# A change to a kernel

A Trainium2 kernel in raw Bass. Each change is traced through the code before it is run; then its result is given, and at the end why.

## The inputs

From the reference program:

~~~python
D_MODEL = 1024
BATCH = 1
SEQ = 256
DEPTH = 1
DEC_BATCH = 8
DEC_SEQ = 1
PAST_LEN = 2048
PAGE_SIZE = 128
HEAD_DIM = 64
ATTN_WIDTH = D_MODEL // 2
ATTN_HEADS = ATTN_WIDTH // HEAD_DIM
IDX_HEADS = 8
IDX_DIM = 64
TOPK_MAX = 256
Q_BLOCK = 128
POOL_WIDTH = D_MODEL - ATTN_WIDTH
POOL_WINDOWS = (2, 4, 8, 16)
POOL_GROUPS = len(POOL_WINDOWS)
POOL_CG = POOL_WIDTH // POOL_GROUPS
POOL_MAX = max(POOL_WINDOWS)
MIX_WIDTH = ATTN_WIDTH + POOL_WIDTH
IN_SPLITS = (ATTN_WIDTH, HEAD_DIM, HEAD_DIM, POOL_WIDTH, IDX_HEADS * IDX_DIM, IDX_DIM, IDX_HEADS)
IN_WIDTH = sum(IN_SPLITS)
N_MEM = 256
MEM_HEADS = 4
MEM_HEAD_DIM = D_MODEL // 8
N_EXPERTS = 32
TOP_K = 4
D_FF = D_MODEL
SWIGLU_LIMIT = 7.0
SWIGLU_ALPHA = 1.702
ROPE_THETA = 10000.0
EPS = 1e-6
NEG = -1e30
kernel_name = 'hymba_dsa_pool_moe_decode_step'
~~~

The reference program's inputs, by name, type and shape:

~~~text
x_prompt: float32 [1, 256, 1024]
x_sample: float32 [8, 1, 1024]
mem_prompt: float32 [1, 256, 1024]
cache_k: float32 [1, 160, 128, 64]
cache_v: float32 [1, 160, 128, 64]
cache_idx_k: float32 [1, 160, 128, 64]
state_pool: float32 [1, 8, 15, 512]
cache_mem_k: float32 [1, 8, 256, 4, 128]
cache_mem_v: float32 [1, 8, 256, 4, 128]
page_table: int32 [8, 16]
norm_mix: float32 [1, 1024]
w_in: float32 [1, 1024, 1736]
pool_w: float32 [1, 4, 128, 128]
pool_scale: float32 [1, 512]
w_o: float32 [1, 1024, 1024]
norm_mem: float32 [1, 1024]
w_mq: float32 [1, 1024, 4, 128]
w_mk: float32 [1, 1024, 4, 128]
w_mv: float32 [1, 1024, 4, 128]
w_mo: float32 [1, 4, 128, 1024]
norm_ffn: float32 [1, 1024]
router_w: float32 [1, 1024, 32]
router_b: float32 [1, 32]
w_up: float32 [1, 32, 1024, 2048]
b_up: float32 [1, 32, 2048]
w_down: float32 [1, 32, 1024, 1024]
b_down: float32 [1, 32, 1024]
norm_final: float32 [1024]
~~~

## The kernel

This version passes the check below. Parts that the changes do not touch are left out, as marked.

~~~python
from contextlib import ExitStack
import numpy as np
import concourse.bass as bass
from concourse import mybir
ALU = mybir.AluOpType
ACT = mybir.ActivationFunctionType
F32 = mybir.dt.float32
BF16 = mybir.dt.bfloat16
I32 = mybir.dt.int32
AX = mybir.AxisListType
P = 128
D = 1024
KD = D // P
# ... lines 14 to 17 left out
HD = 64
# ... lines 19 to 24 left out
NPG = PAST // PAGE
NKEY = PAST + 1
# ... lines 27 to 29 left out
NM = 256
MH = 4
# ... lines 32 to 45 left out
def shape_constants():
# ... lines 47 to 67 left out
    i = p % 16
    shift = np.zeros((P, 9), np.int64)
    for n, s in enumerate(ROUNDS):
        shift[:, n] = i << s
    below = 0x80000000 + ((i - 7) << ROUNDS[0]) - 1
    shift[:, 0] = np.where(i < 8, i << ROUNDS[0], np.where(i < 15, below, 0xFF7FFFFF))
    steps = shift.astype(np.uint32).view(np.float32)
    steps[:, 8] = i + 1
    c["steps"] = steps
    b4, j = p // 32, p % 32
    row_head, row_sample = j % 16, 4 * (j // 16) + b4
    ew = np.zeros((P, P))
    for h in range(8):
        ew[64 + h, row_head == 8 + h] = 1
    c["head_of_row"] = ew
    mb = np.zeros((P, 8))
    ws = np.zeros((P, P))
    eb = np.zeros((P, P))
    for q in range(P):
        mb[q, row_sample[q]] = 1
        if row_head[q] >= 8:
            ws[q, p // 16 == row_sample[q]] = 1
        else:
            eb[row_sample[q] * 16, q] = -BIG
    c["sample_of_row"] = mb
    c["score_rows"] = ws
    c["spread_rows"] = eb
    c["iota64"] = np.tile(np.arange(SLOTS), (P, 1))
    c["before"] = (p[:, None] < p[None, :])
    c["experts"] = np.tile(np.arange(NE), (P, MAX_J - 1))
    c["bases"] = np.tile(np.repeat(np.arange(1, MAX_J) * SLOTS, NE), (P, 1))
    c["item_no"] = (p - (NE - 1))[:, None]
    quota = np.full((P, 3), float(TOPE))
    quota[TS:, 2] = -1000.0
    c["quota"] = quota
    c["first_items"] = np.where(p < NE, p, 0)[:, None]
    c["fold32"] = (p[:, None] % 32 == np.arange(NE)[None, :])
    c["part32"] = np.tile((p % 32)[:, None], (1, SLOTS))
    dg = np.zeros((P, TS, TS))
    dg[:, np.arange(TS), np.arange(TS)] = 1
    c["diag8"] = dg
    return {n: np.ascontiguousarray((v if v.dtype == np.float32 else v.astype(np.float32)).reshape(P, -1))
            for n, v in c.items()}
GROUPS = {
    "first": ["ident", "swap", "cos", "sin", "invcnt", "state_window", "block16", "steps", "head_of_row",
              "sample_of_row", "diag8"],
    "causal": ["causal0", "causal1"],
    "rows": ["score_rows"],
    "spread": ["spread_rows"],
    "late": ["iota64", "before", "experts", "bases", "item_no", "first_items", "part32", "fold32",
             "quota"],
}
def const_layout():
    c = shape_constants()
    where, width = {}, {}
    for g, names in GROUPS.items():
        off = 0
        for n in names:
            where[n] = (g, off, c[n].shape[1])
            off += c[n].shape[1]
        width[g] = off
    return where, width
def psum_jobs():
    js = [("xT", k) for k in range(KD)]
    js += [("z", m) for m in Z_FIRST] + [("rs",)]
    js += [("z", 1), ("sw", 13), ("sw", 9), ("kin",), ("wr",)] + [("kt", i) for i in range(4)]
    js += [("z", 2), ("sw", 10), ("sw", 11)] + [("kt", i) for i in range(4, 8)]
    js += [("z", 3), ("sw", 12), ("sw", 4), ("sw", 0), ("kvn",), ("z", 5), ("sw", 1), ("sw", 2), ("sw", 3)]
    js += [("kt", i) for i in range(8, 12)] + [("is", 0, g, o) for g in range(2) for o in range(2)]
    js += [("z", 6)] + [("kt", i) for i in range(12, 16)] + [("is", 1, g, o) for g in range(2) for o in range(2)]
    js += [("z", 7), ("z", 8)]
    js += [("sl", 0)] + [("kt", i) for i in range(16, 24)]
    js += [("sl", 1), ("sc", 0)] + [("kt", i) for i in range(24, 32)]
    js += [("sl", 2)] + [("lg", 0, g, o) for g in range(2) for o in range(2)]
    js += [("sc", 1), ("sl", 3), ("sc", 2), ("sln",), ("sc", 3), ("scn",)]
    js += [("vt", i) for i in range(5)] + [("cnt", 0)]
    js += [("st",)] + [("vt", i) for i in range(5, 10)] + [("cnt", 1)]
    js += [("lg", 1, 0, o) for o in range(2)] + [("vt", i) for i in range(10, 14)] + [("cnt", 2)]
    js += [("lg", 1, 1, o) for o in range(2)] + [("vt", 14), ("vt", 15), ("un",)]
    js += [("memT", k) for k in range(0, KD, 2)] + [("cnt", 3)]
# ... lines 148 to 155 stand in the diff
    js += [("ckT", i) for i in range(2, 16)]
    js += [("mq", 0), ("mq", 1), ("mq", 2), ("ml", 0, 0), ("mq", 3), ("ml", 1, 0), ("ml", 0, 1), ("ml", 1, 1)]
    js += [("sml",)]
    js += [("mpT", t, m) for t in range(2) for m in range(2)]
    js += [("smT",)]
    js += [("mpv", 0), ("mpv", 1), ("smv", 0), ("smv", 1), ("mpv", 2), ("omt", 0), ("omt", 1), ("mpv", 3)]
    js += [("mo", 0), ("mo", 1), ("rq",)] + [("mo", m) for m in range(2, KD)]
    js += [("ss", 3)]
    js += [("rl",)]
    js += [("xr", r, g) for g in range(2) for r in range(3)]
    js += [("pos",)]
    return js
def build(nc, ins, outs, consts, ybuf):
    (x_prompt, x_sample, mem_prompt, cache_k, cache_v, cache_idx_k, state_pool, cache_mem_k, cache_mem_v,
     page_table, norm_mix, w_in, pool_w, pool_scale, w_o, norm_mem, w_mq, w_mk, w_mv, w_mo, norm_ffn,
     router_w, router_b, w_up, b_up, w_down, b_down, norm_final) = ins
    (y_prompt, y_sample, new_k_p, new_v_p, new_idx_k_p, new_pool_p, new_mem_k_p, new_mem_v_p,
     new_k_s, new_v_s, new_idx_k_s, new_pool_s) = outs
    with ExitStack() as ctx:
        sems = {}
        def S(name):
            if name not in sems:
                sems[name] = ctx.enter_context(nc.semaphore(name))
            return sems[name]
        SHIFT = 8
        NMISC = 16344
        mem = ctx.enter_context(nc.sbuf_tensor("mem", [P, 18 * UNIT + NMISC], F32))
        def at(off, *dims):
            n = int(np.prod(dims))
            v = mem[:, off:off + n]
            names = "abcd"[:len(dims)]
            if len(dims) > 1:
                v = v.rearrange("p (" + " ".join(names) + ") -> p " + " ".join(names),
                                **{names[i]: dims[i] for i in range(1, len(dims))})
            return v
        def home(u):
            return u * UNIT + (SHIFT if u >= 4 else 0)
        def unit(u, *dims):
            return at(home(u), *dims)
        top = [18 * UNIT + SHIFT]
        def misc(*dims):
            off = top[0]
            top[0] += int(np.prod(dims))
            assert top[0] <= 18 * UNIT + NMISC, top[0] - 18 * UNIT
            return at(off, *dims)
        xnT_off = top[0]
        xnT = misc(KD, NT)
        cum_s = at(xnT_off, NKEY)
        qiT_off = top[0]
        mixT = misc(KD, NT)
        qiT = at(qiT_off, 4, NT)
        where, width = const_layout()
        group_at = {"first": top[0], "causal": home(12) + 2048, "rows": home(3) + IN_W,
                    "spread": home(3) + IN_W + P}
        misc(width["first"])
        def const(name, *dims):
            g, a, n = where[name]
            v = at(group_at[g] + a, n)
            if dims:
                v = v.rearrange("p (a b) -> p a b", b=dims[-1])
            return v
        ident = const("ident")
        hT = misc(KD, NT)
        qT_off = top[0]
        qT = misc(4, NT)
        drop = at(qT_off, 1026).bitcast(BF16)
        qmT = qT
        kvT = misc(NT)
        kiT = misc(NT)
        k2 = misc(TP)
        ki2 = misc(TP)
        UT_off = top[0]
        UT = misc(4, 16 + NT)
        temp_off = top[0]
        temp = misc(4, NT)
        mknat = at(temp_off, 2, 512)
        u12 = home(12)
        relu_t = at(u12, 2, 512)
        acc = at(u12 + 1024, 2, TP)
        work = at(u12 + 1536, TP)
        eqb = at(u12 + 1792, TP)
# ... lines 237 to 261 left out
        pnew = misc(P)
# ... lines 263 to 268 left out
        mkT = at(home(12), MH, NM)
        mv = at(home(12) + 1024, 2, 512)
# ... lines 271 to 273 left out
        w_mv_lo, w_mv_hi = unit(6, 4, 512), unit(7, 4, 512)
# ... lines 275 to 289 left out
        spT = at(NKEY, NPG, P)
        spo = at(0, 2, HD)
# ... lines 292 to 367 left out
        def result(eng, *job):
            n = number[job]
            eng.wait_ge(S(f"filled{bank_of(n)}"), n // 8 + 1)
            return banks[bank_of(n)]
# ... lines 372 to 405 left out
        def store_memory(pool):
# ... lines 407 to 411 left out
            wait_drained(pool, "mv", 0)
            wait_drained(pool, "mv", 1)
            for t in range(2):
                pool.dma_start(new_mem_v_p[0, 0, t * P:(t + 1) * P].rearrange("m h e -> m (h e)"), mv[:, t, :]
                               ).then_inc(S("stored_small"), 16)
        @block.sync
        def _(sp):
# ... lines 419 to 455 left out
            wait_filled(sp, "pv", 1)
            load(w_o_sb[:, 0:6, :], w_o_rows[:, 0:6, :], "w_o_in")
            wait_filled(sp, "spv")
            load(w_mq_sb, w_mq[0].rearrange("(k p) h e -> p k (h e)", p=P), "w_mq_in")
            load(at(group_at["late"], width["late"]), consts["late"], "late_tables_in")
            wait_filled(sp, "spo")
# ... lines 462 to 610 left out
        def _(pe):
# ... lines 612 to 772 left out
            sample_score(2)
            b = take(pe, "sln")
            for s in range(2):
                for b4 in range(4):
                    n = 4 * s + b4
                    ins = pe.matmul(b[32 * b4:32 * b4 + 32, 0:1], QB[:, n, :], KN[:, n:n + 1],
                                    start=(s == 0), stop=(s == 1), skip_group_check=True)
            ins.then_inc(filled("sln"), 1)
            sample_score(3)
            b = take(pe, "scn")
            pe.wait_ge(S("relu_s"), 5)
            done(pe.matmul(b[:, 0:1], WS, RL[:, 0, 0:1], start=True, stop=True), "scn")
            for i in range(5):
                turn_values(i)
            count(0)
            b = take(pe, "st")
            pe.wait_ge(S("state_in"), 16)
            for g in range(4):
                ins = pe.matmul(b[:, g * TS:(g + 1) * TS], stn[0:120, g * P:(g + 1) * P],
                                const("state_window", 4, TS)[0:120, g, :], start=True, stop=True)
            done(ins, "st")
            for i in range(5, 10):
                turn_values(i)
            count(1)
            head_products("lg", qT, kvT, k2, 1, (0,))
            for i in range(10, 14):
                turn_values(i)
            count(2)
            head_products("lg", qT, kvT, k2, 1, (1,))
            for i in range(14, 16):
                turn_values(i)
            b = take(pe, "un")
            pe.wait_ge(S("u_scaled"), 1)
            for g in range(4):
                ins = pe.transpose(b[0:23, g * P:(g + 1) * P], UT[:, g, 16 + 241:16 + 264], ident)
            done(ins, "un")
            pe.wait_ge(S("mem_in"), 16)
            for k in range(0, KD, 2):
                b = take(pe, "memT", k)
                for j in range(2):
                    for t in range(2):
                        ins = pe.transpose(b[:, j * 256 + t * P:j * 256 + (t + 1) * P],
                                           mem_nat[:, t, (k + j) * P:(k + j + 1) * P], ident)
                done(ins, "memT", k)
            count(3)
            def turn_probs(t, kt, g):
                b = take(pe, "pT", t, kt, g)
                pe.wait_ge(S("prob_p_ready"), t + 1)
                for i in range(4):
                    ins = pe.transpose(b[:, i * P:(i + 1) * P], prob[t][:, 4 * g + i, kt * P:(kt + 1) * P], ident)
                done(ins, "pT", t, kt, g)
            def memory_product(tag, t, w, lo=0, hi=KD):
                b = take(pe, tag, t) if lo == 0 else banks[bank_of(number[tag, t])]
                for k in range(lo, hi):
                    ins = pe.matmul(b[:, :], memT[:, k, t * P:(t + 1) * P], w[k // 4][:, k % 4, :],
                                    start=(k == 0), stop=(k == KD - 1))
                if hi == KD:
                    done(ins, tag, t)
            pe.wait_ge(S("w_mk_lo_in"), 16)
            for k in range(0, KD, 2):
                wait_drained(pe, "memT", k)
            for t in range(2):
                memory_product("mk", t, (w_mk_lo, w_mk_hi), 0, 4)
                count(4 + 2 * t)
                pe.wait_ge(S("w_mk_hi_in"), 16)
                memory_product("mk", t, (w_mk_lo, w_mk_hi), 4, KD)
                count(5 + 2 * t)
            b = take(pe, "ge")
            pe.wait_ge(S("row_count"), 1)
            done(pe.matmul(b[:, 0:1], const("block16"), small[:, 13:14], start=True, stop=True), "ge")
            pe.wait_ge(S("pooled_ready"), 4)
            pe.wait_ge(S("pooled_s"), 4)
            pe.wait_ge(S("pool_w_in"), 16)
            for g in range(4):
                b = take(pe, "pw", g)
                done(pe.matmul(b[:, 0:NT], pw_sb[:, g, :], pooled[:, g, :], start=True, stop=True), "pw", g)
            for g in range(2):
                turn_probs(0, 0, g)
            pe.wait_ge(S("w_mv_in"), 16)
            memory_product("mv", 0, (w_mv_lo, w_mv_hi))
# ... lines 853 to 859 stand in the diff
                b = take(pe, "mb", c)
                done(pe.matmul(b[:, :], spread, drop[:, c * 512:(c + 1) * 512], start=True, stop=True), "mb", c)
            b = take(pe, "mbn")
            done(pe.matmul(b[:, 0:1], spread, drop[:, PAST:NKEY], start=True, stop=True), "mbn")
            for t in range(2):
                b = take(pe, "pv", t)
                for kt in range(t + 1):
                    for g in range(2):
                        wait_drained(pe, "pT", t, kt, g)
                for pair in range(4):
                    for kt in range(t + 1):
                        for o in range(2):
                            ins = pe.matmul(b[64 * o:64 * o + 64, pair * P:(pair + 1) * P], kvn[:, kt, 64:128],
# ... lines 873 to 879 stand in the diff
                b = take(pe, "mkT", g)
                for i in range(2):
                    for t in range(2):
                        h = 2 * g + i
# ... lines 884 to 889 stand in the diff
                for i in range(4):
                    ins = pe.transpose(b[:, i * P:(i + 1) * P], LG[:, (4 * g + i) * P:(4 * g + i + 1) * P], ident)
                done(ins, "spT", g)
            b = take(pe, "spn")
            done(pe.transpose(b[0:1, 0:P], LG[:, PAST:NKEY], ident), "spn")
            b = take(pe, "spv")
            for i in range(16):
                wait_drained(pe, "vt", i)
            for g in range(4):
                wait_drained(pe, "spT", g)
            wait_drained(pe, "spn")
            pe.wait_ge(S("vflat_in"), 16)
            values = V2.rearrange("p (s b g) d -> p s b g d", s=2, b=4)
            newest = vflat[0:1, :].rearrange("p (s b d) -> p s b d", s=2, b=4)
            for pg in range(NPG):
                for b4 in range(4):
                    pe.matmul(b[32 * b4:32 * b4 + 32, 0:2 * HD], spT[:, pg, 32 * b4:32 * b4 + 32], values[:, :, b4, pg, :],
                              start=(pg == 0), stop=False, skip_group_check=True)
            for b4 in range(4):
                ins = pe.matmul(b[32 * b4:32 * b4 + 32, 0:2 * HD], pnew[0:1, 32 * b4:32 * b4 + 32], newest[:, :, b4, :],
                                start=False, stop=True, skip_group_check=True)
            done(ins, "spv")
            b = take(pe, "spo")
            wait_drained(pe, "spv")
            for s in range(2):
                ins = pe.transpose(b[0:HD, s * P:(s + 1) * P], spo[:, s, :], ident)
            done(ins, "spo")
            wait_drained(pe, "spo")
            wait_drained(pe, "pv", 0)
            wait_drained(pe, "pv", 1)
            for g in range(4):
                wait_drained(pe, "pw", g)
            pe.wait_ge(S("w_o_in"), 32)
            for m in range(KD):
                b = take(pe, "wo", m)
                for k in range(KD):
                    ins = pe.matmul(b[:, 0:NT], w_o_sb[:, k, m * P:(m + 1) * P], mixT[:, k, :],
                                    start=(k == 0), stop=(k == KD - 1))
                done(ins, "wo", m)
            def turn_cached(i):
                b = take(pe, "ckT", i)
                n = i // 2
                for j in range(2):
                    h = 2 * (i % 2) + j
                    for t in range(2):
                        ins = pe.transpose(b[:, j * NM + t * P:j * NM + (t + 1) * P],
                                           km_raw[:, n, t, h * P:(h + 1) * P], ident)
                done(ins, "ckT", i)
            def memory_query(h):
                b = take(pe, "mq", h)
                for k in range(KD):
                    pe.wait_ge(S("xn_ready"), KD + k + 1)
                    ins = pe.matmul(b[:, 0:NT], w_mq_sb[:, k, h * P:(h + 1) * P], xnT[:, k, :],
                                    start=(k == 0), stop=(k == KD - 1))
                done(ins, "mq", h)
            def memory_logits(t, g):
                b = take(pe, "ml", t, g)
                wait_drained(pe, "mkT", g)
                for i in range(2):
                    h = 2 * g + i
                    wait_drained(pe, "mq", h)
                    ins = pe.matmul(b[:, i * NM:(i + 1) * NM], qmT[:, h, t * P:(t + 1) * P], mkT[:, h, :],
                                    start=True, stop=True)
                done(ins, "ml", t, g)
            pe.wait_ge(S("km_in"), 16)
            for i in range(2):
                turn_cached(i)
            sum_squares(2)
            for i in range(2, 16):
                turn_cached(i)
            pe.wait_ge(S("w_mq_in"), 16)
            for h in range(3):
                memory_query(h)
            memory_logits(0, 0)
            memory_query(3)
            memory_logits(1, 0)
            memory_logits(0, 1)
            memory_logits(1, 1)
            b = take(pe, "sml")
            pe.wait_ge(S("qmz_ready"), MH)
            for i in range(16):
                wait_drained(pe, "ckT", i)
            for n in range(TS):
                for h in range(MH):
                    ins = pe.matmul(b[32 * h:32 * h + 32, 0:NM], QMZ[:, h, n, :], KmT[:, n, h, :],
                                    start=(n == 0), stop=(n == TS - 1), skip_group_check=True)
            done(ins, "sml")
            for t in range(2):
                for m in range(2):
                    b = take(pe, "mpT", t, m)
                    pe.wait_ge(S("mprob_ready"), t + 3)
                    for h in range(MH):
                        ins = pe.transpose(b[:, h * P:(h + 1) * P], mprob[:, t, h * NM + m * P:h * NM + (m + 1) * P],
                                           ident)
                    done(ins, "mpT", t, m)
            b = take(pe, "smT")
            pe.wait_ge(S("smp_ready"), 1)
            for m in range(2):
                ins = pe.transpose(b[:, m * P:(m + 1) * P], smp[:, m * P:(m + 1) * P], ident)
            done(ins, "smT")
            def memory_values(h):
                b = take(pe, "mpv", h)
                for t in range(2):
                    for m in range(2):
                        wait_drained(pe, "mpT", t, m)
                for m in range(2):
                    ins = pe.matmul(b[:, 0:TP], mv[:, m, h * P:(h + 1) * P], mprobT[:, m, h, :],
# ... lines 997 to 1287 left out
        def _(act):
            def copy(out, in_, *job):
                ins = act.activation(out, in_, ACT.Copy)
                if job:
                    ins.then_inc(drained(*job), 1)
                return ins
# ... lines 1294 to 1319 left out
            def keep_z(m):
                b = result(act, "z", m)
                if m == 13:
                    copy(kiT[0:72, :], b[0:72, 0:NT], "z", m)
                elif m == 4:
                    copy(kvT, b[:, 0:NT], "z", m)
                elif m in ROPED:
                    copy(roped(m), b[:, 0:NT], "z", m)
                else:
                    if m == 5:
                        act.wait_ge(S("zeroed"), 2)
                    copy(UT[:, m - 5, 16:16 + NT], b[:, 0:NT], "z", m)
            def keep_keys(i):
                b = result(act, "kt", i)
                i8 = i % 8
                copy(KT[i // 8 % 2][:, :, 4 * i8:4 * i8 + 4], b[:, :].rearrange("p (t g) -> p g t", t=4), "kt", i)
            def keep_logits(c):
# ... lines 1337 to 1340 left out
                copy(LGq[:, c], b[:, :].rearrange("p (g t) -> p g t", g=NPG), "sl", c)
            def keep_scores(c):
                b = result(act, "sc", c)
                copy(XSq[:, c], b[:, :].rearrange("p (g t) -> p g t", g=NPG), "sc", c)
# ... lines 1345 to 1355 left out
            copy(kin[:, 0:2, :], b[:, 0:144].rearrange("p (t c) -> p t c", t=2))
            copy(kin[0:TS, 2, :], b[0:TS, 144:216], "kin")
            for i in range(4):
                keep_keys(i)
            keep_z(2)
            for i in range(4, 8):
                keep_keys(i)
            keep_z(3)
            b = result(act, "kvn")
            copy(kvn[:, 0:2, :], b[:, 0:256].rearrange("p (t c) -> p t c", t=2))
            copy(kvn[0:TS, 2, :], b[0:TS, 256:384], "kvn")
            keep_z(5)
            for i in range(8, 12):
                keep_keys(i)
            keep_products(0)
            keep_z(6)
            for i in range(12, 16):
                keep_keys(i)
            keep_products(1)
            keep_z(7)
            keep_z(8)
            keep_logits(0)
            for i in range(16, 24):
                keep_keys(i)
            keep_logits(1)
            keep_scores(0)
            for i in range(24, 32):
                keep_keys(i)
            keep_logits(2)
            keep_scores(1)
            keep_logits(3)
            keep_scores(2)
            b = result(act, "sln")
            wait_filled(act, "sc", 2)
            act.activation(RL[:, 0, 0:1], b[:, 0:1], ACT.Relu).then_inc(S("relu_s"), 1)
            copy(LG[:, PAST:NKEY], b[:, 0:1], "sln")
            keep_scores(3)
            b = result(act, "scn")
            copy(XS[:, PAST:NKEY], b[:, 0:1], "scn")
            def exps(t):
                act.wait_ge(S("max_p"), t + 1)
                for h in range(NH):
                    ins = act.activation(prob[t][:, h, :], prob[t][:, h, :], ACT.Exp,
                                         bias=stat[:, 8 * t + h:8 * t + h + 1],
                                         accum_out=stat[:, 16 + 8 * t + h:17 + 8 * t + h])
                ins.then_inc(S("exp_p"), 1)
            def keep_values(i):
                b = result(act, "vt", i)
                copy(V2[:, :, 4 * i:4 * i + 4], b[:, :].rearrange("p (d g) -> p g d", d=4), "vt", i)
            def keep_probs(t, kt):
                for g in range(2):
                    b = result(act, "pT", t, kt, g)
                    copy(probT[t][:, kt, 4 * g:4 * g + 4, :], b[:, :].rearrange("p (h q) -> p h q", h=4), "pT", t, kt, g)
            for i in range(16):
                keep_values(i)
            b = result(act, "un")
            wait_drained(act, "sw", 3)
            copy(un[0:23, :], b[0:23, :], "un")
            for k in range(0, KD, 2):
                b = result(act, "memT", k)
                copy(memT[:, k:k + 2, :], b[:, :].rearrange("p (k t) -> p k t", k=2), "memT", k)
            exps(0)
            act.wait_ge(S("stored_un"), 32)
            b = result(act, "mk", 0)
            copy(mknat[:, 0, :], b[:, :], "mk", 0)
            exps(1)
            b = result(act, "mk", 1)
            copy(mknat[:, 1, :], b[:, :], "mk", 1)
            for g in range(4):
                b = result(act, "pw", g)
                act.activation(mixT[:, 4 + g, :], b[:, 0:NT], ACT.Copy, scale=gains[:, 24 + g:25 + g]
                               ).then_inc(drained("pw", g), 1)
            keep_probs(0, 0)
            act.wait_ge(S("sums_inverted"), 2)
            for h in range(NH):
                ins = act.activation(prob[1][:, h, :], prob[1][:, h, :], ACT.Copy, scale=stat[:, 24 + h:25 + h])
            ins.then_inc(S("prob_p_ready"), 1)
            b = result(act, "mv", 0)
            copy(mv[:, 0, :], b[:, :], "mv", 0)
            for kt in range(2):
                keep_probs(1, kt)
# ... lines 1437 to 1455 stand in the diff
                           ).then_inc(drained("spv"), 1)
            squares(2, "wo")
            act.wait_ge(S("stored_mk"), 32)
            wait_filled(act, "mkT", 1)
            root(2)
            for i in (0, 1, 2, 3, 4, 5, 6, 7, 8, 10, 12, 14):
                b = result(act, "ckT", i)
                copy(KmT[:, i // 2, 2 * (i % 2):2 * (i % 2) + 2, :], b[:, :].rearrange("p (h m) -> p h m", h=2), "ckT", i)
            scale = float(P) ** -0.5
            def keep_query(h):
                b = result(act, "mq", h)
                copy(qmT[:, h, :], b[:, 0:NT], "mq", h)
            def memory_exps(t, g):
                b = result(act, "ml", t, g)
                act.wait_ge(S("max_m"), t + 2 * g + 1)
                for i in range(2):
                    h = 2 * g + i
                    ins = act.activation(mprob[:, t, h * NM:(h + 1) * NM], b[:, i * NM:(i + 1) * NM], ACT.Exp,
                                         bias=stat[:, 4 * t + h:4 * t + h + 1], scale=scale,
                                         accum_out=stat[:, 16 + 4 * t + h:17 + 4 * t + h])
                ins.then_inc(drained("ml", t, g), 1)
            act.activation(stat[:, 60:61], stat[:, 61:62], ACT.Exp)
            for h in range(3):
                keep_query(h)
            memory_exps(0, 0)
            keep_query(3)
            memory_exps(1, 0)
            memory_exps(0, 1)
            memory_exps(1, 1)
            b = result(act, "sml")
            act.wait_ge(S("max_m"), 5)
            act.activation(smp, b[:, 0:NM], ACT.Exp, bias=stat[:, 32:33], scale=scale, accum_out=stat[:, 33:34]
                           ).then_inc(drained("sml"), 1)
            for t in range(2):
                for m in range(2):
                    b = result(act, "mpT", t, m)
                    copy(mprobT[:, m, :, t * P:(t + 1) * P], b[:, :].rearrange("p (h q) -> p h q", h=4), "mpT", t, m)
            def keep_values_of(h):
                b = result(act, "mpv", h)
                copy(omT[:, h, 0:TP], b[:, 0:TP], "mpv", h)
            keep_values_of(0)
            keep_values_of(1)
            for s in range(2):
                b = result(act, "smv", s)
                copy(os_[:, s, :], b[:, :], "smv", s)
            keep_values_of(2)
            keep_values_of(3)
            squares(3, "mo")
            b = result(act, "ss", 3)
            act.activation(std_t[:, 0:2], b[:, 0:2], ACT.Sqrt, bias=stat[:, 61:62], scale=1.0 / D)
            act.activation(std_t[0:TS, 2:3], b[0:TS, 2:3], ACT.Sqrt, bias=stat[0:TS, 61:62], scale=1.0 / D
                           ).then_inc(drained("ss", 3), 1)
            wait_filled(act, "xr", 2, 0)
            act.wait_ge(S("rstd_ready"), 2)
            for r, g in ((2, 0), (0, 1), (0, 0), (2, 1), (1, 0), (1, 1)):
                w = ROWS[r]
                b = result(act, "xr", r, g)
                if (r, g) == (1, 0):
                    wait_filled(act, "xr", 2, 1)
                out = xn01[:, r, g * 512:(g + 1) * 512] if r < 2 else etab[0:TS, g * 512:(g + 1) * 512]
                act.activation(out.rearrange("p (c q) -> p c q", c=4), b[0:w, :].rearrange("p (q c) -> p c q", c=4),
                               ACT.Copy, scale=rstd_t[0:w, r:r + 1]).then_inc(drained("xr", r, g), 1)
            def copy_tokens(nth):
                act.wait_ge(S("xe_full"), nth)
                act.activation(xe, banks[0][:, :], ACT.Copy).then_inc(S("xe_copied"), 1)
            def copy_turned(nth):
                act.wait_ge(S("xet_full"), nth)
                act.activation(xeT.rearrange("p c q -> p (c q)"), banks[1][:, :], ACT.Copy).then_inc(S("xet_copied"), 1)
            act.wait_ge(S("top_ready"), 1)
            for r in range(3):
                w = ROWS[r]
                act.activation(expr[0:w, r, :], lgr[0:w, r, :], ACT.Exp, bias=stat[0:w, r:r + 1]).then_inc(S("exp_r"), 1)
            copy_tokens(1)
            copy_turned(1)
            act.wait_ge(S("gates_turned"), 1)
            act.wait_ge(S("zeroed"), 5)
            gate_bank = [banks[n] for n in (2, 5, 6, 7) if n != bank_of(number[("pos",)])][0]
            act.activation(ST[0:NE, :], gate_bank[0:NE, 0:NT], ACT.Copy).then_inc(S("st_copied"), 1)
            act.wait_ge(S("list_ready"), 3)
            loops = act.value_load(n_loops[0:1, :], min_val=1, max_val=2)
            def turn_out(dst, n):
                act.wait_ge(S("st_full"), n + 1)
                act.activation(dst, banks[2][:, 0:NT], ACT.Copy).then_inc(S("st_copied"), 1)
            def expert(b, n, pair, last, own_rows=True):
# ... lines 1540 to 1574 left out
        def _(dve):
# ... lines 1576 to 1816 left out
            for c in range(4):
                b = result(dve, "mb", c)
                v = LG[:, c * 512:(c + 1) * 512]
                dve.tensor_tensor_reduce(v, v, b[:, :], HD ** -0.5, -FMAX, ALU.add, ALU.max, stat[:, 36 + c:37 + c]
                                         ).then_inc(drained("mb", c), 1)
            b = result(dve, "mbn")
            v = LG[:, PAST:NKEY]
            dve.tensor_scalar(v, v, b[:, 0:1], HD ** -0.5, ALU.add, ALU.mult).then_inc(drained("mbn"), 1)
            wait_drained(dve, "mbn")
            link(dve.tensor_copy(stat[:, 40:41], v))
            for c in range(4):
                wait_drained(dve, "mb", c)
            dve.tensor_reduce(stat[:, 0:1], stat[:, 36:41], AX.X, ALU.max, negate=True).then_inc(S("max_s"), 1)
            for g in range(3):
                b = result(dve, "spT", g)
                dve.tensor_copy(spT[:, 4 * g:4 * g + 4, :], b[:, :].rearrange("p (g r) -> p g r", g=4)
                                ).then_inc(drained("spT", g), 1)
# ... lines 1834 to 1836 left out
            b = result(dve, "spo")
# ... lines 1838 to 1840 left out
            ins.then_inc(drained("spo"), 1)
# ... lines 1842 to 2110 left out
~~~

## The check

Each version is built for the chip and then run in the instruction-level simulator with its race detector on. The run must end, and the outputs must be finite and agree with the reference within bounds. A version can fail by a data race, a semaphore race, a deadlock, NaN or inf, wrong values, a read of memory that it has not written, or a refusal by the build. The simulator fills memory that was never written with NaN and refuses most reads of bytes that still belong to an earlier tile. The race detector takes semaphore waits and drains, with what follows from them, as order. Queue order serves between TensorE's matmuls and transposes, except in the row-tile case below; on another engine it does not order a compute instruction's write after an earlier compute instruction's read, whatever the distance. It also counts as data races, when nothing orders them, two engines on one PSUM bank and 32-partition quadrant, reads included; two matmuls from different row tiles of one tiling mode into one bank and quadrant; and two Pool instructions in which different Q7 cores both read or both write the same 16 partitions, the cores being counted from each operand's start partition. A wait on an engine's compute instruction covers its earlier compute instructions. Most reads of SBUF or PSUM bytes last written under another tensor's name are refused, padding included.

## Change 1, to the kernel above

~~~diff
--- before.py
+++ after.py
@@ -148,8 +148,8 @@
     js += [("mk", 0), ("cnt", 4), ("cnt", 5), ("mk", 1), ("cnt", 6), ("cnt", 7), ("ge",)]
     js += [("pw", g) for g in range(4)] + [("pT", 0, 0, g) for g in range(2)] + [("mv", 0)]
     js += [("pT", 1, kt, g) for kt in range(2) for g in range(2)]
-    js += [("mv", 1)] + [("mb", c) for c in range(4)] + [("mbn",)]
-    js += [("pv", 0), ("pv", 1), ("mkT", 0), ("mkT", 1)]
+    js += [("mb", c) for c in range(4)] + [("mbn",)]
+    js += [("pv", 0), ("pv", 1), ("mkT", 0), ("mkT", 1), ("mv", 1)]
     js += [("spT", g) for g in range(4)] + [("spn",), ("spv",), ("spo",)]
     js += [("wo", m) for m in range(KD)]
     js += [("ckT", 0), ("ckT", 1), ("ss", 2)]
@@ -853,7 +853,6 @@
             for kt in range(2):
                 for g in range(2):
                     turn_probs(1, kt, g)
-            memory_product("mv", 1, (w_mv_lo, w_mv_hi), 0, 2)
             pe.wait_ge(S("drop_ready"), 1)
             pe.wait_ge(S("spread_ready"), 1)
             for c in range(4):
@@ -873,7 +872,6 @@
                                             probT[t][:, kt, 2 * pair + o, :], start=(kt == 0), stop=(kt == t),
                                             skip_group_check=True)
                 done(ins, "pv", t)
-            memory_product("mv", 1, (w_mv_lo, w_mv_hi), 2, KD)
             wait_drained(pe, "mk", 0)
             wait_drained(pe, "mk", 1)
             for g in range(2):
@@ -884,6 +882,7 @@
                         ins = pe.transpose(b[:, i * NM + t * P:i * NM + (t + 1) * P],
                                            mknat[:, t, h * P:(h + 1) * P], ident)
                 done(ins, "mkT", g)
+            memory_product("mv", 1, (w_mv_lo, w_mv_hi))
             for g in range(4):
                 b = take(pe, "spT", g)
                 pe.wait_ge(S("exp_s"), g + 1)
@@ -1437,19 +1436,19 @@
             for t in range(2):
                 b = result(act, "pv", t)
                 copy(mixT[:, 0:4, t * P:(t + 1) * P], b[:, :].rearrange("p (h q) -> p h q", h=4), "pv", t)
+            for g in range(2):
+                b = result(act, "mkT", g)
+                copy(mkT[:, 2 * g:2 * g + 2, :], b[:, :].rearrange("p (h m) -> p h m", h=2), "mkT", g)
+            b = result(act, "mv", 1)
+            copy(mv[:, 1, :], b[:, :], "mv", 1)
+            b = result(act, "spT", 3)
+            copy(spT[:, 12:16, :], b[:, :].rearrange("p (g r) -> p g r", g=4), "spT", 3)
+            b = result(act, "spn")
+            copy(pnew[0:1, :], b[0:1, 0:P], "spn")
             act.wait_ge(S("max_s"), 1)
             for c in range(4):
                 v = LG[:, c * 512:(c + 1) * 512 if c < 3 else NKEY]
                 act.activation(v, v, ACT.Exp, bias=stat[:, 0:1], accum_out=stat[:, 41 + c:42 + c]).then_inc(S("exp_s"), 1)
-            b = result(act, "mv", 1)
-            copy(mv[:, 1, :], b[:, :], "mv", 1)
-            for g in range(2):
-                b = result(act, "mkT", g)
-                copy(mkT[:, 2 * g:2 * g + 2, :], b[:, :].rearrange("p (h m) -> p h m", h=2), "mkT", g)
-            b = result(act, "spT", 3)
-            copy(spT[:, 12:16, :], b[:, :].rearrange("p (g r) -> p g r", g=4), "spT", 3)
-            b = result(act, "spn")
-            copy(pnew[0:1, :], b[0:1, 0:P], "spn")
             b = result(act, "spv")
             act.wait_ge(S("prob_s_ready"), 1)
             act.activation(spo, b[:, 0:2 * HD].rearrange("p (s d) -> p s d", s=2), ACT.Copy, scale=stat[:, 2:3]
~~~

### Trace

1. The diff, hunk by hunk.
 - `psum_jobs`: `("mv", 1)` moves from before `mb` to after `("mkT", 1)`, so the numbers of `mb`, `mbn`, `pv`, `mkT` each fall by one. Everything from `spT` on keeps its number.
 - PE: the first part of the `mv 1` product (k 0 to 1) before `mb` is removed.
 - PE: the second part (k 2 to 7) after `pv` is removed.
 - PE: the whole product is issued after the `mkT` transposes.
 - ACT: the copies of `mkT`, `mv 1`, `spT 3` and `spn` move ahead of the `max_s` wait and of the four Exp activations that increment `exp_s`.

2. PE order against the job list. PE now takes pT(1,..), mb 0-3, mbn, pv 0, pv 1, mkT 0, mkT 1, mv 1, spT 0-3, spn, spv, spo. The list gives the same sequence, so every `take` meets its own number in order. `memory_product` with `lo=0, hi=KD` takes the bank, runs k = 0 to 7 with start at k = 0 and stop at k = 7, then signals `done`. No half-open `mv` 1 group is left across other jobs.

3. ACT order up to the moved block. ACT copies pv 0 and pv 1 into `mixT`, then executes `result(act, "mkT", g)`. PE fills `mkT` after `wait_drained(pe, "mk", 0)` and `("mk", 1)`, which ACT signalled far earlier. The mkT takes need banks whose previous jobs, eight numbers back, are drained. Counting back from mkT 0: pv 1, pv 0, mbn, mb 3, mb 2, mb 1, mb 0, then pT(1,1,1), which is the eighth. From mkT 1 the eighth back is mb 0. DVE drains mb 0 without an ACT step shown in its way. From mv 1 the eighth back is mb 1, also DVE.

4. Does ACT get past `b = result(act, "mv", 1)`? PE reaches mv 1 after mkT 1; `w_mv_in` was waited for before mv 0, and `memT` stays live as before unless overwritten. That copy closes.

5. Next on ACT is `b = result(act, "spT", 3)`, which waits on `filled{bank}` at `n // 8 + 1` for job spT 3. PE raises it only at `done(ins, "spT", g)` with g = 3. The PE loop before it reads:
 `b = take(pe, "spT", g)` / `pe.wait_ge(S("exp_s"), g + 1)`.
 For g = 0 PE needs `exp_s` >= 1; for g = 3 it needs 4.

6. Who increments `exp_s`? The line `act.activation(v, v, ACT.Exp, ...).then_inc(S("exp_s"), 1)` in the ACT loop over c, and that loop now stands after the copies of spT 3 and spn. Values on the first trip: `exp_s` = 0, PE stops at g = 0 wanting 1, and spT 0 is never transposed. ACT stops at `result(act, "spT", 3)`. ACT executes in order, so the Exp at c = 0 is never issued. Can another engine raise `exp_s`? The name is used for LG exponentials; the printed lines show no other increment, and the four increments match exactly the waits 1 to 4. An extra incrementer in left-out lines would contradict PE waiting per quarter on the exponentials it transposes.

7. Could `filled` for that bank already satisfy the wait? `result` demands count `n // 8 + 1`, one per use of the bank. PE's increments come one per job, and the preceding job on that bank gives only `n // 8`. Assuming `bank_of` is the modulo mapping that this count implies, the wait is not met early. No pass-through exists.

8. Do other engines break the cycle? DVE signals `max_s` after `mb` and `mbn`, then waits at `result(dve, "spT", g)` for g = 0, also unfilled. SP waits for `spv` and `spo`, which come later. The cycle is: PE at spT 0 waits for ACT's Exp c = 0; ACT waits for PE's spT 3.

9. Is anything met before it? `mkT` lies at `home(12)`, `mv` at `home(12) + 1024`. Moving the mkT copies before the Exp loop removes ACT's own `max_s` wait from in front of them. Could the former user of unit 12 still be live? `acc`, `work` and `eqb` lie in that unit (acc at +1024, work at +1536), and `mv 0` was already copied to +1024 earlier in ACT. For `mkT` at +0 to +1023, `relu_t` is an older tenant; PE's `drop_ready` wait before `mb` precedes mkT on PE, and ACT's `result` on mkT follows it. The prompt `prob` ready waits also precede. A race there is not shown. `store_memory` still waits for both `mv` drains, with the same meaning. `mknat` is read by the same transposes. In `pnew` and `spT` (columns from NKEY), the write comes after the hang point.

10. Weighing: the two-engine wait cycle occurs on every schedule, since it rests only on semaphore counts and in-order issue. A race earlier is only possible and no printed line supports one. The forecast is that the run stops with PE on `exp_s` >= 1 and ACT on the spT 3 fill.

Verdict before the run: it deadlocks (chance of passing: 2 in 100).

### Result

The version deadlocked.

~~~text
DeadlockException: Deadlock detected!
simulate(): machine quiescent with 36 timeline(s) still parked — deadlock:
  core 0 I-2257: parked on SemWait { wait: SyncWait { sync_type: semaphore, id: 183, ant_name: Some("xn_ready"), wait_mode: sem_ge_imm, wait_value: Some(16), wait_reg: None }, receive_overhead_ns: 35 }
  core 0 I-3103: parked on SemWait { wait: SyncWait { sync_type: semaphore, id: 198, ant_name: Some("exp_s"), wait_mode: sem_ge_imm, wait_value: Some(1), wait_reg: None }, receive_overhead_ns: 29 }
  core 0 I-7258: parked on SemWait { wait: SyncWait { sync_type: semaphore, id: 166, ant_name: Some("filled3"), wait_mode: sem_ge_imm, wait_value: Some(19), wait_reg: None }, receive_overhead_ns: 8 }
[cut]
~~~

## Trying a fix

Steps 5, 6 and 8 found it. The message's `exp_s` >= 1 matches PE's wait at `spT` 0; `filled3` >= 19, whose line names no job, is likely a `spT` fill. The rest is cut. The Exp loop must precede only the copies of `spT` 3 and `spn`.

~~~diff
--- before.py
+++ after.py
@@ -1442,12 +1442,12 @@
             b = result(act, "mv", 1)
             copy(mv[:, 1, :], b[:, :], "mv", 1)
+            act.wait_ge(S("max_s"), 1)
+            for c in range(4):
+                v = LG[:, c * 512:(c + 1) * 512 if c < 3 else NKEY]
+                act.activation(v, v, ACT.Exp, bias=stat[:, 0:1], accum_out=stat[:, 41 + c:42 + c]).then_inc(S("exp_s"), 1)
             b = result(act, "spT", 3)
             copy(spT[:, 12:16, :], b[:, :].rearrange("p (g r) -> p g r", g=4), "spT", 3)
             b = result(act, "spn")
             copy(pnew[0:1, :], b[0:1, 0:P], "spn")
-            act.wait_ge(S("max_s"), 1)
-            for c in range(4):
-                v = LG[:, c * 512:(c + 1) * 512 if c < 3 else NKEY]
-                act.activation(v, v, ACT.Exp, bias=stat[:, 0:1], accum_out=stat[:, 41 + c:42 + c]).then_inc(S("exp_s"), 1)
             b = result(act, "spv")
             act.wait_ge(S("prob_s_ready"), 1)
~~~

ACT raises `exp_s` to 4 before it asks for `spT` 3, so PE can fill all four jobs. The `mkT` and `mv` 1 copies stay early and need only PE work before `spT`. The remaining risk is the later `mv` 1 product: k 0 and 1 are now read after `pv` 1, where SP starts loading `w_o_sb[:, 0:6, :]`, and a left-out wait on `mkT` 1 may have covered `mv` 1. Both are less likely than a clean run. Chance of passing: 80 in 100.

The patched version passed the check.

The run confirms the repair; the patched version was not run on a chip. It cures the deadlock and keeps the late, undivided `mv` 1 product and the early `mkT` and `mv` 1 copies. It gives up only the early `spT` 3 and `spn` copies. The forecast's "need only PE work before `spT`" is false: the takes of `mkT` 1 and `mv` 1 also wait for DVE to drain `mb` 0 and `mb` 1.

## Why change 1 failed

The deciding rule comes from the code's waits and from the Trainium skill's PSUM page, which makes the ScalarE queue strict FIFO: ACT cannot reach an increment that stands behind its own wait. Before the change, the `max_s` wait and the four Exps stood ahead of both copies, so `exp_s` reached 4 without any `spT` fill. A chip would hang too (not run).

The trace in hindsight. The forecast was right. Steps 5 and 6 decided it, and both hold. Step 6 inferred that no left-out line raises `exp_s`; the message, with a wait parked at >= 1, bears out that nothing raised it in time. Step 7 assumed the modulo form of `bank_of`, which remains unseen. The message shows PE's half of the cycle by name and leaves ACT's half likely; the patched version, which differs only in where the `max_s` wait and the four Exps stand, bears it out by running to the end. Step 9 left open a race over unit 12; the patched version keeps the early `mkT` and `mv` 1 copies, and its run reports none.

To carry over. When copies on one engine are moved ahead of instructions that increment a semaphore, check whether the producer of each copied result waits, directly or through another engine, for one of those increments, since an in-order queue then closes a cycle.
